# A change to a kernel

A Trainium2 kernel in raw Bass. Each change is traced through the code before it is run; then its result is given, and at the end why.

## The inputs

From the reference program:

~~~python
D_MODEL = 1024
BATCH = 1
SEQ = 256
DEPTH = 1
GRID_W = 64
D_MIX = D_MODEL
HEAD_DIM = 64
N_Q_HEADS = 8
N_KV_HEADS = 2
GQA_GROUP = N_Q_HEADS // N_KV_HEADS
ATTN_W = N_Q_HEADS * HEAD_DIM
KV_W = N_KV_HEADS * HEAD_DIM
LRU_W = D_MIX - ATTN_W
LRU_BLOCKS = 8
LRU_BW = LRU_W // LRU_BLOCKS
LRU_C = 8.0
CONV_W = 4
CONV_PAD_L = 2
ROPE_THETA = 10000.0
ROPE_HALF = HEAD_DIM // 2
Q_BLOCK = 128
N_EXPERTS = 32
TOP_K = 4
D_FF = D_MODEL
SWIGLU_ALPHA = 1.702
SWIGLU_LIMIT = 7.0
MOE_BLOCK = 256
NORM_EPS = 1e-5
IN_W = ATTN_W + 2 * KV_W + 2 * LRU_W
DEPTH_2 = 2
MEM_LEN = 256
N_EVEN = (DEPTH_2 + 1) // 2
N_ODD = DEPTH_2 // 2
EPS = 1e-6
A_HEADS = 4
A_WIDTH = D_MODEL // 2
HEAD_DIM_2 = A_WIDTH // A_HEADS
IDX_HEADS = 16
IDX_DIM = 64
TOPK_MAX = 256
ROPE_THETA_2 = 500000.0
POOL_WINDOWS = (2, 4, 8, 16)
B_WIDTH = D_MODEL - A_WIDTH
POOL_GROUP = B_WIDTH // len(POOL_WINDOWS)
AB_SIZES = (A_WIDTH, A_WIDTH, A_WIDTH, B_WIDTH, IDX_HEADS * IDX_DIM, IDX_HEADS, IDX_DIM)
C_HEADS = 4
def setup_inputs(seed=0):
    out = dict(first_inputs(seed))
    for name, value in second_inputs(seed + 1).items():
        if name != "x":
            out[name + "_2"] = value
    return out
def setup_inputs(seed=0):
    import zlib
    import numpy as np
    out = dict(_drawn_inputs(seed))
    spreads = {}
    factors = {'b_gate': 7.039,
     'b_up': 8.0,
     'b_down': 6.932,
     'norm_cross_2': 8.0,
     'norm_mem_2': 5.876,
     'a_q_norm_2': 8.0,
     'a_k_norm_2': 8.0,
     'conv_b_in_2': 5.544,
     'conv_dw_b_2': 3.117,
     'conv_ln_b_2': 6.406,
     'cross_q_norm_2': 8.0,
     'cross_k_norm_2': 8.0}
    for name, (base, spread) in spreads.items():
        noise = np.random.default_rng([zlib.crc32(name.encode()), seed]).standard_normal(out[name].shape)
        drawn = base * np.exp(spread * noise) if base else spread * noise
        out[name] = __import__('jax').numpy.asarray(drawn.astype(out[name].dtype))
    for name, factor in factors.items():
        out[name] = (out[name] * factor).astype(out[name].dtype)
    return out
~~~

## The kernel

This version passes the check below. Parts that the changes do not touch are left out, as marked.

~~~python
from contextlib import ExitStack
import numpy as np
import concourse.bass as bass
from concourse import mybir
F32 = mybir.dt.float32
I32 = mybir.dt.int32
ALU = mybir.AluOpType
ACT = mybir.ActivationFunctionType
AX = mybir.AxisListType.X
P = 128
T = 256
D = 1024
# ... lines 13 to 96 left out
def build(nc, x, mem, stream, vecs, tables, moe_b, b_down, w_router, b_router, mem_kv, out):
    with ExitStack() as ctx:
# ... lines 99 to 107 left out
        B = sb("B", [P, 12560])
# ... lines 109 to 238 left out
        names = """x_loaded vec_loaded consts_loaded router_loaded mem_loaded bd_loaded pads_ready units_done
# ... lines 240 to 247 left out
            iq_ready irot_in iqn_ready iw_ready iscore_mm relu_ready relu_used
# ... lines 249 to 254 left out
        S = {n: sem(n) for n in names}
# ... lines 256 to 389 left out
        def _(pe):
# ... lines 391 to 841 left out
                        select_T(n, False, PS[4])
                    for kk in range(2):
                        for h in range(2):
                            mm = down(j, kk, h)
                mm.then_inc(M["y_mm"], 1)
                turn_tokens(n + 1, 0)
                pe.wait_ge(M["selT_ready"], n + 2)
                for c in range(C):
                    if c == 0:
                        pe.wait_ge(M["y_half"], n + 1)
                    if c == 4:
                        pe.wait_ge(M["y_ready"], n + 2)
                    mm = pe.matmul(PS[c // 2][:, (c % 2) * T:(c % 2 + 1) * T], yS[:, c * P:(c + 1) * P],
                                   selgT[:, :], start=False, stop=False, skip_group_check=True)
                    if frees and c == 0:
                        mm.then_inc(S["units_done"], 1)
                mm.then_inc(M["wscat_mm"], 1)
            def tokens_of(e):
                return pe.value_load(load[0:1, bass.ds(e, 1)], min_val=0, max_val=T)
            def expert(e):
                pe.wait_ge(M["xs_ready"], nth(e, 0))
                with pe.If(tokens_of(e) < NARROW + 1):
                    narrow_pass(e, e)
                with pe.Else():
                    wide_pass(e, e, True)
                pe.nop()
            def kept_expert(e):
                here = pe.bass.cur_bb
                pe.wait_ge(M["xs_ready"], nth(e, 0))
                pe.br_cond(tokens_of(e) < NARROW + 1, "pe_kept_narrow", "pe_kept_wide")
                pe.bass.switch_bb("pe_kept_narrow", parent=here)
                narrow_pass(e, e)
                pe.br("pe_kept_done")
                pe.bass.switch_bb("pe_kept_done", parent=here)
                return here
            def expert_in_blocks(e):
                for b in range(BLOCKS):
                    pe.wait_ge(M["xs_ready"], nth(e * BLOCKS + b, 0))
                    wide_pass(e * BLOCKS + b, e, b == BLOCKS - 1)
            def experts(one, kept_one):
                slots = {pe.engine: LOOP_SLOT}
                with pe.bass.Fori(0, KEPT, engines=[pe.engine], head_slot=slots) as e:
                    one(e)
                pe.wait_ge(S["kept_loaded"], 160)
                here = kept_one(KEPT)
                with pe.bass.Fori(KEPT + 1, E, engines=[pe.engine], head_slot=slots) as e:
                    one(e)
                return here
            pe.wait_ge(S["flag_ready"], 1)
            most = pe.value_load(flag[0:1, 0:1], min_val=0, max_val=T)
            entry = pe.bass.cur_bb
            pe.br_cond(most > WIDE, "pe_general", "pe_common")
            pe.bass.switch_bb("pe_common", parent=entry)
            first_tokens()
            kept_from = experts(expert, kept_expert)
            pe.wait_ge(M["y_ready"], E + 1)
            pe.wait_ge(M["selT_ready"], E + 1)
            scatter_halves(E, 0)
            scatter_halves(E, 1)
            pe.br("pe_rest")
            pe.bass.switch_bb("pe_rest", parent=entry)
            pe.wait_ge(S["bd_loaded"], 16)
            for c in range(C):
                mm = pe.matmul(PS[c // 2][:, (c % 2) * T:(c % 2 + 1) * T], bd[:, c * P:(c + 1) * P], GT[:, :],
                               start=False, stop=True, skip_group_check=True)
                if c % 2:
                    mm.then_inc(S["moe_mm"], 1)
            stationary(AT["iqa"], two(0), xg, gained(2), {(0, 7): lambda: stat(2)})
            stationary(AT["iqa"] + 1, two(1), xg, None, {(0, 1): lambda: spread(2)})
            u = AT["ikiw"]
            await_unit(u)
            for k in range(C):
                pe.wait_ge(S["xn_ready"], 4 * SCALED[2] + k // 2 + 1)
                pe.matmul(PS[5][:, 0:T], tile(u, k), xn[:, k, :], start=(k == 0), stop=(k == C - 1))
            for b in range(2):
                for k in range(C):
                    mm = pe.matmul(PS[5][:, T + 16 * b:T + 16 * b + 16], xn[:, k, b * P:(b + 1) * P],
                                   ring[:, slot_of(u), C * P + 16 * k:C * P + 16 * k + 16],
                                   start=(k == 0), stop=(k == C - 1))
            mm.then_inc(S["units_done"], 1)
# ... lines 922 to 928 stand in the diff
                    keys = (b + 1) * P
                    for h in (2 * p, 2 * p + 1):
                        rows = slice(IDX * (h % 2), IDX * (h % 2 + 1))
                        mm = pe.matmul(two(INDEX_BANKS[h % 4])[:, b, 0:keys], iqr[rows, p, b * P:(b + 1) * P],
                                       ikn[rows, 0:keys], start=True, stop=True)
                        if b:
                            mm.then_inc(S["iscore_mm"], 1)
            for j in range(4):
                if j < 2:
                    pe.wait_ge(S["iq_ready"], j + 2)
                else:
                    pe.wait_ge(S["dqk_ready"], j - 1)
                stationary((AT["dq"] + j), two(2 + j % 2), xn)
                for p in (2 * j, 2 * j + 1):
                    index_scores(p)
                pe.wait_ge(S["dsq_ready"], j + 1)
                if j:
                    pe.wait_ge(S["dqn_ready"], j)
                pe.matmul(PS[4][:, :], tb("ones"), tsq[:, j % 2, :], start=True, stop=True)\
                    .then_inc(S["dstat_mm"], 1)
            pe.wait_ge(S["relu_ready"], 16)
            for j in range(2):
                stationary(AT["u"] + j, two(j), xn)
            for w in range(2):
                u = AT["dv"] + w
                await_unit(u)
                for kk in range(4):
                    for b in range(2):
                        k = 4 * w + kk
                        mm = pe.matmul(PS[6 + b][:, :], xn[:, k, b * P:(b + 1) * P],
                                       ring[:, slot_of(u), 512 * kk:512 * kk + 512],
                                       start=(k == 0), stop=(k == C - 1))
                mm.then_inc(S["units_done"], 1)
            u = AT["pool"]
            await_unit(u)
            pe.wait_ge(S["pooled_ready"], 4)
            for g in range(4):
                mm = pe.matmul(two(g // 2)[:, g % 2, :], tile(u, g), w1[:, g, 0:T], start=True, stop=True)
            mm.then_inc(S["units_done"], 1)
            def score2(a, bank):
                pe.wait_ge(S["dqn_ready"], 4)
                h = a - 8
                for b in range(2):
                    mm = pe.matmul(bank[:, b, :], dqk[:, h, b * P:(b + 1) * P], dqk[:, 4 + h, :],
                                   start=True, stop=True)
                return mm
            def output2(a, bank):
                h = a - 8
                for kb in range(2):
                    mm = pe.matmul(bank[:, 0, :], dv[:, kb, h * P:(h + 1) * P], pT[:, a % 2, kb, :],
                                   start=(kb == 0), stop=(kb == 1))
                return mm
            pe.wait_ge(S["dv_ready"], 2)
            def pooled_part(a):
                j = a - 8
                if j == 0:
                    pe.wait_ge(S["pool_mix"], 4)
                elif j >= 2:
                    pe.wait_ge(S["nmax_ready"], a + 1)
                part_linear(AT["ab_out"] + j, j, mix, (4, 5, 6, 7), True, None)
            heads(8, 4, score2, output2, pooled_part)
            for j in range(4):
                part_linear(AT["ab_out"] + j, j, mix, (0, 1, 2, 3), False, (S["o_ready"], 9) if j == 0 else None)
            def cross(l):
                cq, c_o = AT[f"cq{l}"], AT[f"co{l}"]
                def query(j):
                    if j >= 2:
                        pe.wait_ge(S["cq_raw"], 4 * l + j - 1)
                    if j == 0:
                        first_unit(cross_norm(l), cq, two(0))
                    else:
                        stationary(cq + j, two(j % 2), xn, normed(cross_norm(l)) if j == 1 else None)
                def score(a, bank):
                    h = (a - 12) % 4
                    pe.wait_ge(S["cq_raw"], 4 * l + h + 1)
                    for b in range(2):
                        for c in range(2):
                            mm = pe.matmul(bank[:, b, :], cqn[l][:, 2 * h + c, b * P:(b + 1) * P],
                                           ckn[l][:, 2 * h + c, :], start=(c == 0), stop=(c == 1))
                    return mm
# ... lines 1009 to 1145 left out
        def _(act):
# ... lines 1147 to 1345 left out
                f(xw[:, 4:8, 0:NARROW], pb[:, :, 0:NARROW], ACT.Copy)
                f(xw[:, 0:4, NARROW:WIDE], pb[:, :, NARROW:WIDE], ACT.Copy).then_inc(M["xs_ready"], 1)
            def selected(n, bank):
                act.wait_ge(M["selT_mm"], n + 1)
                f(selgT, bank[:, 0:T], ACT.Copy).then_inc(M["selT_ready"], 1)
            def halves(n):
                for kind in range(2):
                    name, dst = (("g", gA), ("u", uA))[kind]
                    act.wait_ge(M[f"{name}_mm"], nth(n, 0))
                    f(dst[0], PS[4 + kind][:, :], ACT.Copy).then_inc(M[f"{name}_ready"], 1)
                act.wait_ge(M["sig_in"], nth(n, 0))
                f(sg, ge[0], ACT.Sigmoid, scale=1.702).then_inc(M["sig_ready"], 1)
            def wide_halves(n):
                for w in range(2):
                    act.wait_ge(M["g_mm"], nth(n, w))
                    f(gA[w], PS[4 + w][:, :], ACT.Copy).then_inc(M["g_ready"], 1)
                for w in range(2):
                    act.wait_ge(M["sig_in"], nth(n, w))
                    f((sg, gA[0])[w], ge[w], ACT.Sigmoid, scale=1.702).then_inc(M["sig_ready"], 1)
                act.wait_ge(M["u_mm"], nth(n, 0))
                f(uA[0], PS[6][:, :], ACT.Copy).then_inc(M["u_ready"], 1)
                copy_picked(n + 1, 0)
                act.wait_ge(M["u_mm"], nth(n, 1))
                f(uA[1], PS[7][:, :], ACT.Copy).then_inc(M["u_ready"], 1)
            def act_pass(n, wide):
                if wide:
                    copy_picked(n, 1)
                    widen_xs(n)
                    f(small[:, 24:25], V("eps6"), ACT.Sigmoid)
                    wide_halves(n)
                else:
                    f(small[:, 24:25], V("eps6"), ACT.Sigmoid)
                    act.wait_ge(M["g_mm"], nth(n, 0))
                    for name in ("xgt_ready", "xs_ready", "y_half"):
                        act.sem_inc(M[name], 1)
                    halves(n)
                    copy_picked(n + 1, 0)
                if wide:
                    selected(n, PS[4])
                    act.wait_ge(M["y_mm"], n + 1)
                    f(yS[:, 0:512], PS[6][:, :], ACT.Copy).then_inc(M["y_half"], 1)
                    f(yS[:, 512:D], PS[7][:, :], ACT.Copy).then_inc(M["y_ready"], 1)
                    copy_xs(n + 1)
                else:
                    copy_xs(n + 1)
                    act.wait_ge(M["y_mm"], n + 1)
                    f(yS[:, 0:512], PS[6][:, :], ACT.Copy).then_inc(M["y_ready"], 1)
                    selected(n, PS[7])
                    for name in ("g_ready", "u_ready", "sig_ready"):
                        act.sem_inc(M[name], 1)
            act.wait_ge(S["flag_ready"], 1)
            most = act.value_load(flag[0:1, 0:1], min_val=0, max_val=T)
            with act.If(most > WIDE):
                first_tokens()
                with act.Fori(0, E) as e:
                    for b in range(BLOCKS):
                        act_pass(e * BLOCKS + b, True)
            with act.Else():
                first_tokens()
                with act.Fori(0, E) as e:
                    with act.If(act.value_load(load[0:1, bass.ds(e, 1)], min_val=0, max_val=T) < NARROW + 1):
                        act_pass(e, False)
                    with act.Else():
                        act_pass(e, True)
                    act.nop()
            for j in range(4):
                act.wait_ge(S["moe_mm"], j + 1)
                f(xT[:, 2 * j:2 * j + 2, :], two(j), ACT.Copy).then_inc(S["xmoe_ready"], 1)
                squares(2, j)
            deviation(2, "eps5")
            act.wait_ge(S["std_ready"], DEVS[2] + 2)
            f(nst2[:, :], nst2[:, :], ACT.Sqrt, scale=1.0 / D, bias=V("eps6")).then_inc(S["std_ready"], 1)
            copy_spread(2)
            act.wait_ge(S["pads_ready"], 7)
            act.wait_ge(S["units_done"], AT["ikiw"] + 1)
            f(tv[:, 0, 0:T], PS[5][:, 0:T], ACT.Copy).then_inc(S["iq_ready"], 1)
            f(iw[:, :, :], PS[5][:, T:T + 32].rearrange("p (a b) -> p a b", a=2), ACT.Copy, scale=1.0 / 32)\
                .then_inc(S["iw_ready"], 1)
            for j in range(2):
                act.wait_ge(S["units_done"], AT["iqb"] + j + 1)
# ... lines 1426 to 1431 stand in the diff
                f(rl[h % 2][:, 0, 0:P], bank[:, 0, 0:P], ACT.Relu)
                f(rl[h % 2][:, 1, :], bank[:, 1, :], ACT.Relu).then_inc(S["relu_ready"], 1)
            for j in range(4):
# ... lines 1435 to 1442 stand in the diff
                for h in range(4 * j, 4 * j + 4):
                    relu(h)
                act.wait_ge(S["dstat_mm"], j + 1)
                if j:
                    act.wait_ge(S["dqn_ready"], j)
                f(std[:, :], PS[4][:, :], ACT.Sqrt, scale=1.0 / P, bias=V("eps6")).then_inc(S["dstd_ready"], 1)
            for j in range(2):
                act.wait_ge(S["units_done"], AT["u"] + j + 1)
                f(up[:, 2 * j:2 * j + 2, 16:272], two(j), ACT.Copy).then_inc(S["u_ready"], 1)
            act.wait_ge(S["units_done"], AT["dv"] + 2)
            for b in range(2):
                f(dv[:, b, :], PS[6 + b][:, :], ACT.Copy).then_inc(S["dv_ready"], 1)
            act.wait_ge(S["relu_used"], 16)
            act.wait_ge(S["units_done"], AT["pool"] + 1)
            for g in range(4):
                f(mix[:, 4 + g, :], two(g // 2)[:, g % 2, :], ACT.Identity, scale=V("pool_scale", g))\
                    .then_inc(S["pool_mix"], 1)
            heads(8, 4, 1.0, lambda a: tv[:, a % 2, :].rearrange("p (b t) -> p b t", b=2),
                  lambda a, bank: f(mix[:, a - 8, :], bank[:, 0, :], ACT.Copy))
            def cross(l):
                first = 12 + 4 * l
                def query(j):
                    p = 4 * l + j
                    if j == 0:
                        await_first(cross_norm(l))
                    else:
                        act.wait_ge(S["units_done"], AT[f"cq{l}"] + j + 1)
                    if p >= 2:
                        act.wait_ge(S["cqstat_mm"], p - 1)
                    src = un if j == 0 else two(j % 2)
                    f(tsq[:, p % 2, :].rearrange("p (a t) -> p a t", a=2), src[:, :, :], ACT.Square)\
                        .then_inc(S["cqsq_ready"], 1)
                    for c in range(2):
                        last = f(cqn[l][:, 2 * j + c, :], src[:, c, :], ACT.Identity,
                                 scale=V(f"cqg{l}", c))
                    last.then_inc(S["cq_raw"], 1)
                def last_query(a):
                    if a == first:
                        query(3)
                def last_deviation(a):
                    if a == first:
                        act.wait_ge(S["cqstat_mm"], 4 * l + 4)
                        f(rq[:, 6:8], PS[0][:, T + 6:T + 8], ACT.Sqrt, scale=1.0 / T, bias=V("eps6"))\
                            .then_inc(S["cqstd_ready"], 1)
                for j in range(3):
                    query(j)
                act.wait_ge(S["cqstat_mm"], 4 * l + 3)
                f(rq[:, 0:6], PS[5][:, T:T + 6], ACT.Sqrt, scale=1.0 / T, bias=V("eps6")).then_inc(S["cqstd_ready"], 1)
                heads(first, 4, rq, lambda a: two(2 + a % 2),
                      lambda a, bank: f(co[l][:, 2 * (a - first):2 * (a - first) + 2, :], bank, ACT.Copy),
                      last_query, None, last_deviation)
            def ffn(l):
                for g in range(NG):
                    if g == 0:
                        await_first(cross_norm(l) + 1)
                    else:
                        act.wait_ge(S["units_done"], AT[f"ffn{l}"] + ffn_gate_unit(g) + 1)
                    f(fs[g % 2][:, :, :], two(4 + 2 * (g % 2)) if g else un[:, :, :], ACT.Sigmoid)\
                        .then_inc(S["f_sig"], 1)
            norm(3)
            cross(0)
            norm(4)
            ffn(0)
            norm(5)
            for h in range(2):
                chain.mark(f(fold[64 * h:64 * (h + 1), :], tb("ident")[64 * h:64 * (h + 1), 64 * h:64 * (h + 1)], ACT.Copy))
            def tap(t):
                f(diag[:, t % NDIAG, :], fold, ACT.Copy, scale=V("dw", ON_PE[0] * TAPS + t))\
                    .then_inc(S["diag_ready"], 1)
            for j in range(8):
                if j == 2:
                    chain.settle()
                for t in range(3 * j - 6, min(3 * j - 3, NDIAG)):
                    if j >= 2:
                        tap(t)
                if j == 0:
                    await_first(5)
                else:
                    act.wait_ge(S["units_done"], AT["conv_in"] + j + 1)
                if j >= 2:
# ... lines 1523 to 1555 left out
        def _(dve):
# ... lines 1557 to 1924 left out
            def index_rotary(i, src, rot, dst):
# ... lines 1926 to 1931 left out
                tt(dst, part, rot, ALU.add).then_inc(S["iqn_ready"], 1)
                dve.wait_ge(S["iqn_ready"], i + 1)
# ... lines 1934 to 2253 left out
~~~

## The check

Each version is built for the chip and then run in the instruction-level simulator with its race detector on. The run must end, and the outputs must be finite and agree with the reference within bounds. A version can fail by a data race, a semaphore race, a deadlock, NaN or inf, wrong values, a read of memory that it has not written, or a refusal by the build. The simulator fills memory that was never written with NaN and refuses most reads of bytes that still belong to an earlier tile.

## Change 1, to the kernel above

~~~diff
--- before.py
+++ after.py
@@ -922,7 +922,7 @@
             stationary(AT["iqb"], two(2), xn)
             stationary(AT["iqb"] + 1, two(3), xn)
             def index_scores(p):
-                pe.wait_ge(S["iqn_ready"], 5)
+                pe.wait_ge(S["iqn_ready"], 3 if p < 4 else 4 if p < 6 else 5)
                 if p >= 2:
                     pe.wait_ge(S["relu_ready"], 2 * p - 2)
                 for b in range(2):
@@ -1426,6 +1426,8 @@
                 f(iqr[:, 4 + 2 * j:6 + 2 * j, :], two(2 + j), ACT.Copy).then_inc(S["iq_ready"], 1)
             def relu(h):
                 act.wait_ge(S["iscore_mm"], h + 1)
+                if h == 0:
+                    act.wait_ge(S["iqn_ready"], 5)
                 if h >= 2:
                     act.wait_ge(S["relu_used"], h - 1)
                 bank = two(INDEX_BANKS[h % 4])
@@ -1435,8 +1437,6 @@
                 act.wait_ge(S["units_done"], AT["dq"] + j + 1)
                 if j >= 2:
                     act.wait_ge(S["dstat_mm"], j - 1)
-                if j == 1:
-                    act.wait_ge(S["iqn_ready"], 5)
                 f(tsq[:, j % 2, :], PS[2 + j % 2][:, :], ACT.Square).then_inc(S["dsq_ready"], 1)
                 f(dqk[:, 2 * j:2 * j + 2, :], two(2 + j % 2), ACT.Identity, scale=V("aq" if j < 2 else "ak"))\
                     .then_inc(S["dqk_ready"], 1)
~~~

### Trace

1. Hunk 1, PE `index_scores(p)`: `iqn_ready` 5 becomes 3 for p 0..3, 4 for p 4, 5 and 5 for p 6, 7; it touches `iqr[rows, p, ...]`, `ikn` and the banks `two(INDEX_BANKS[h % 4])`. Hunk 2, ACT `relu(0)`: a new wait `iqn_ready` 5 ahead of the `rl` writes. Hunk 3, ACT: the wait `iqn_ready` 5 at j == 1, ahead of the second `tsq` write, is removed.

2. Producers. The visible tail is `tt(dst, part, rot, ALU.add).then_inc(S["iqn_ready"], 1)` followed by `dve.wait_ge(S["iqn_ready"], i + 1)`, so call i takes the count to i + 1, on one engine. Five counts suit one key tile plus eight p-columns of `iqr` in four pairs. The two raw ACT copies fill columns `4 + 2 * j:6 + 2 * j`, that is 4, 5 and 6, 7, which supports the pair size.

3. Does count 3 cover what p 0..3 reads? They read `ikn` and columns 0..3: three calls if the key and the two iqa pairs come first. Columns 4, 5 would be call 3 (count 4) and 6, 7 call 4 (count 5), matching the new thresholds. The raw copies arrive in that order: the key gives `iq_ready` 1, then iqb gives 2 and 3. The call order itself is in left-out lines; the printed lines agree with it and show none against it.

4. PE trips. j=0: wait `iq_ready` 2, dq into `two(2)`, p=0 and p=1 at count 3. Then wait `dsq_ready` 1 and write `PS[4]`. j=1: wait `iq_ready` 3, dq+1 into `two(3)`, then p=2 waits `relu_ready` 2. j=2: p=4 waits count 4 and `relu_ready` 6; j=3: p=6 waits count 5 and `relu_ready` 10, p=7 `relu_ready` 12.

5. How far can PE run before count 5? `relu_ready` 2 comes only after `relu(0)`, which now waits for count 5. So p=2 onward still follows the whole rotary. The early work is heads 0..3 in the four index banks, the first `PS[4]` statistic and dq+1 in bank 3.

6. Do those early writes hit data still in use? Bank 3 held iqb+1; ACT copies it out and raises `iq_ready` to 3, which PE waits for. Bank 2 is covered by `iq_ready` 2. Bank 5's `iw` copy sits ahead of the copy raising `iq_ready` to 2 on ACT, which the Trainium skill's PSUM page calls strict FIFO, with attached increments firing on completion. Banks 0 and 1 held iqa, whose results are within count 3. A rotary read of PSUM in calls 3 and 4 would be the exposure, but those inputs have already been copied into `iqr`.

7. Bank reuse inside the scores: heads 4, 5 (p=2) return to the banks of heads 0, 1 and wait `relu_ready` 2; p=7 heads 14, 15 reuse those of 10, 11 and wait 12. Those lines are unchanged and sufficient.

8. Does removing the j == 1 wait expose `tsq[:, 1, :]` or the later `dqk` writes? On ACT, j=0 runs `tsq` half 0, `dqk[:, 0:2]`, then `relu(0)` with the count-5 wait. Every ACT instruction after it, j=1's `tsq` included, follows that wait. The guard moved earlier. The j=0 `tsq` and `dqk` writes were ahead of the guard before too.

9. Previously `relu(0)` received count 5 through `iscore_mm` 1; now PE gives only count 3, so `rl` writes could have met rotary scratch. The new wait stands before both `rl` writes, so any such overlap is ordered. `iscore_mm` still rises once per head, in the b=1 branch.

10. Can ACT hang at the new wait? Count 5 needs `iq_ready` 3, raised by ACT before this loop. In the old order PE held all scores, and so `relu(0)`, until count 5, so the rotary completed without any score, relu or dstat. `relu_used` and `dstd_ready` consumers lie after that. No cycle forms.

11. Is any semaphore use ambiguous? Waits are at-least tests on `iqn_ready`, whose visible producer is one engine with ordered increments; no clear is added. Operands, shapes and storage are unchanged.

12. The riskiest new access is PE reading `ikn` and columns 0 and 1 while calls 3 and 4 still run; `iqn_ready` 3 closes it given the order suggested in step 3. The residual risk is that hidden order and any PSUM use in the later calls. The forecast is a pass.

Verdict before the run: it passes the check (chance of passing: 83 in 100).

### Result

The version passed the check.

## Why change 1 passed

A near version failed with a data race:

~~~text
RaceCondition: Single-core race (core 0)
WRITE(B) without proper synchronization with prior op READ(B) which is DVE instruction #662, but this WRITE is only synchronized with DVE instructions through #656.
Prior Instruction I-7625 : DVE TensorTensor wait:S[dve_chain]>=134 out=[dt.float32@B_set+1536:[[12560, 128], [1, 512]]] in=[dt.float32@B_set+9680:[[12560, 128], [1, 512]], dt.float32@B_set+4128:[[12560, 128], [1, 512]]] op=AluOpType.add  update:S[iqn_ready]++1
Current Instruction I-6096 : ACT Activation wait:S[iscore_mm]>=1 out=[dt.float32@B_set+9680:[[12560, 128], [1, 128]]] in=[dt.float32@bank0_set:[[512, 128], [1, 128]], 0, 1, 0] func=ActivationFunctionType.Relu 
~~~

From that version to this one:

~~~diff
--- before.py
+++ after.py
@@ -1427,4 +1427,6 @@
             def relu(h):
                 act.wait_ge(S["iscore_mm"], h + 1)
+                if h == 0:
+                    act.wait_ge(S["iqn_ready"], 5)
                 if h >= 2:
                     act.wait_ge(S["relu_used"], h - 1)
@@ -1436,6 +1438,4 @@
                 if j >= 2:
                     act.wait_ge(S["dstat_mm"], j - 1)
-                if j == 1:
-                    act.wait_ge(S["iqn_ready"], 5)
                 f(tsq[:, j % 2, :], PS[2 + j % 2][:, :], ACT.Square).then_inc(S["dsq_ready"], 1)
                 f(dqk[:, 2 * j:2 * j + 2, :], two(2 + j % 2), ACT.Identity, scale=V("aq" if j < 2 else "ak"))\
~~~

The change lets PE score heads 0..3 while the rotary is still running. The easiest place to break is the score's consumer: `relu(0)` writes `rl` through `f(rl[h % 2][:, 0, 0:P], bank[:, 0, 0:P], ACT.Relu)`. The near version's message shows the clash. ACT I-6096, holding only `wait:S[iscore_mm]>=1`, writes `B_set+9680`. DVE I-7625, a rotary add that updates `iqn_ready`, reads `B_set+9680` with a row of 512. The relu output therefore lies in rotary scratch.

In the kernel before the change, `index_scores` waited for `iqn_ready` 5 before any score, so `iscore_mm` 1 carried that order to ACT. With the threshold at 3 it does not: the message says ACT was synchronized with DVE only through #656, while the read is #662. The near version's own `iqn_ready` 5 wait stood at `if j == 1`, after `relu(0)` in ACT's order.

The passing version puts `act.wait_ge(S["iqn_ready"], 5)` inside `relu` under `if h == 0`, ahead of both `rl` writes. Later ACT work, including the second `tsq` write, follows it on the same queue. The rule, that a write must be ordered after the earlier read of the same bytes, comes from the message.

On a chip. No chip run of this version is shown, and a pass in the simulator leaves that open.

The trace in hindsight. The forecast was right. Step 9 decided it: it named `rl` meeting rotary scratch, with the new wait closing it; step 8 showed that removing the later wait costs nothing. The near run confirms the overlap that step 9 held only as possible. Steps 2 and 3 rested on left-out lines for the order of the rotary calls, and step 6 partly did for the iqa banks; the pass supports threshold 3 for p 0 and 1 in the simulator. From p 2 on, the `relu_ready` wait already follows count 5, as step 5 found, so the run does not test the lower thresholds there. Step 10's claim that the rotary needs no score follows from the printed earlier wait, since the kernel before the change passed with count 5 ahead of every score; only the place of the `relu_used` and `dstd_ready` consumers leaned on unseen lines, and the run ended.

To carry over. When a producer's wait is lowered, check what its consumer on another engine inherited through it: writes into scratch that a third engine still reads must still be ordered after those reads, here by their own wait ahead of the first write.
